# A change to a kernel

A Trainium2 kernel in Tile. Each change is traced through the code before it is run; then its result is given, and at the end why.

## The inputs

From the reference program:

~~~python
D_MODEL = 1024
BATCH = 1
SEQ = 512
DEPTH = 2
EPS = 1e-6
DA_HEADS = 8
DA_QK_DIM = 64
DA_V_DIM = 2 * DA_QK_DIM
DA_WIDTH = DA_HEADS * DA_V_DIM
Q_BLOCK = 128
ML_HEADS = 4
ML_QK_DIM = 128
ML_V_DIM = 256
ML_WIDTH = ML_HEADS * ML_V_DIM
ML_CHUNK = 128
CONV_WIDTH = 4
SG_GROUPS = 8
SG_CHUNK = 128
SG_WIDTH = 2 * D_MODEL
SG_GROUP_DIM = SG_WIDTH // SG_GROUPS
EVEN_SIZES = (
    DA_HEADS * 2 * DA_QK_DIM,
    DA_HEADS * 2 * DA_QK_DIM,
    DA_WIDTH,
    DA_WIDTH,
    2 * ML_HEADS * ML_QK_DIM,
    ML_WIDTH,
    ML_HEADS,
    ML_HEADS,
    ML_WIDTH,
    ML_WIDTH,
)
EVEN_IN = sum(EVEN_SIZES)
ODD_SIZES = (SG_WIDTH, SG_WIDTH, SG_WIDTH)
ODD_IN = sum(ODD_SIZES)
DEPTH_2 = 1
N_META = 16
CONV_WIDTH_2 = 3
D_CONV = D_MODEL
CONV_GROUPS = 16
SB_HEAD_DIM = 64
SB_HEADS = 16
D_ATTN = SB_HEADS * SB_HEAD_DIM
N_BRANCH = 2
D_IN = 3 * D_CONV + 3 * D_ATTN + N_BRANCH * D_MODEL
D_FF = 2816
RMS_EPS = 1e-6
_drawn_inputs = setup_inputs
def setup_inputs(seed=0):
    out = dict(first_inputs(seed))
    for name, value in second_inputs(seed + 1).items():
        if name != "x":
            out[name + "_2"] = value
    return out
def setup_inputs(seed=0):
    import zlib
    import numpy as np
    out = dict(_drawn_inputs(seed))
    spreads = {}
    factors = {'l0_b_igate': 64.0,
     'l0_conv_b': 3.16,
     'l0_lambda_q2': 5.565,
     'l0_lambda_k2': 27.493,
     'b_gate_2': 8.0,
     'l0_lambda_q1': 64.0,
     'l0_lambda_k1': 64.0}
    for name, (base, spread) in spreads.items():
        noise = np.random.default_rng([zlib.crc32(name.encode()), seed]).standard_normal(out[name].shape)
        drawn = base * np.exp(spread * noise) if base else spread * noise
        out[name] = __import__('jax').numpy.asarray(drawn.astype(out[name].dtype))
    for name, factor in factors.items():
        out[name] = (out[name] * factor).astype(out[name].dtype)
    return out
~~~

## The kernel

This version passes the check below. Parts that the changes do not touch are left out, as marked.

~~~python
import itertools
from contextlib import ExitStack
import concourse.bass as bass
import concourse.tile as tile
from concourse import mybir
from concourse._compat import with_exitstack
F32 = mybir.dt.float32
F32R = mybir.dt.float32r
BF16 = mybir.dt.bfloat16
AF = mybir.ActivationFunctionType
ALU = mybir.AluOpType
AX = mybir.AxisListType
PSUM = bass.MemoryType.PSUM
EPS = 1e-6
MARK = lambda n: None
NEG = -1.0e30
SET_LN_EXP = 6
SET_GELU = 11
SET_SIGMOID = 2
D = 1024
S = 512
KT = 8
META = 16
L2 = 528
Q0 = 12
NQ = 516
HQ = 258
FF = 2816
@with_exitstack
def kernel_body(ctx: ExitStack, tc: tile.TileContext, a, out):
    nc = tc.nc
    V, A, G, T = nc.vector, nc.scalar, nc.gpsimd, nc.tensor
    pp = ctx.enter_context(tc.tile_pool(name="pp", bufs=1, space=PSUM))
    dr = ctx.enter_context(tc.tile_pool(name="dr", bufs=1, space=bass.MemoryType.DRAM))
    const = ctx.enter_context(tc.tile_pool(name="const", bufs=1))
    xsp = ctx.enter_context(tc.tile_pool(name="xsp", bufs=18))
    wrp = ctx.enter_context(tc.tile_pool(name="wrp", bufs=3))
    wsp = ctx.enter_context(tc.tile_pool(name="wsp", bufs=3))
    nrm = ctx.enter_context(tc.tile_pool(name="nrm", bufs=1))
    def load_set(set_id):
        ins = mybir.InstLoadActFuncSet(
            name=nc.get_next_instruction_name(), act_func_set_id=set_id,
            engine=mybir.EngineType.Activation, ins=[], outs=[])
        tc.keep_in_program_order(A.add_instruction(ins))
    rings = {}
    def banks(**kinds):
        rings.clear()
        rings.update((kind, itertools.cycle(ids)) for kind, ids in kinds.items())
    def pst(kind, n=512, name="ps"):
        return pp.tile([128, n], F32, tag=f"b{next(rings[kind])}", name=name)
    banks(mm=(0, 1, 2), at=(3, 4, 5, 6, 7))
    def split(src, hi, lo):
        A.copy(hi, src)
        V.tensor_tensor(lo, src, hi.bitcast(F32), op=ALU.subtract)
    def split_scaled(src, sc, hi, lo):
        A.activation(hi, src, AF.Copy, scale=sc)
        V.scalar_tensor_tensor(lo, src, sc, hi.bitcast(F32), op0=ALU.mult, op1=ALU.subtract)
    def load_w(w, k0, nk, c0, ncol):
        raw = wrp.tile([128, nk, ncol], F32, tag="wraw", name="wraw")
        nc.sync.dma_start(raw, w[k0 * 128:(k0 + nk) * 128, c0:c0 + ncol].rearrange("(k p) c -> p k c", p=128))
        return raw
    def split_w(raw, pool=None, tag=""):
        pool = pool or wsp
        sh = list(raw.shape)
        hi = pool.tile(sh, F32R, tag="whi" + tag, name="whi")
        lo = pool.tile(sh, F32R, tag="wlo" + tag, name="wlo")
        split(raw, hi, lo)
        return hi, lo
    def mm3(ps, ah, al, bh, bl, first, last, **kw):
        T.matmul(ps, lhsT=ah, rhs=bh, start=first, stop=False, **kw)
        T.matmul(ps, lhsT=ah, rhs=bl, start=False, stop=False, **kw)
        T.matmul(ps, lhsT=al, rhs=bh, start=False, stop=last, **kw)
    def w_cols(w, c0, n):
        for c in range(c0, c0 + n, 128):
            yield split_w(load_w(w, 0, KT, c, 128))
    def proj(wt, xs, c0, n):
        ps = pst("mm", n)
        wh, wl = wt
        for k in range(KT):
            mm3(ps, wh[:, k, :], wl[:, k, :], xs[k][0][:, c0:c0 + n], xs[k][1][:, c0:c0 + n], k == 0, k == KT - 1)
        return ps
    def ctile(shape, dt=F32, name="c"):
        return const.tile(shape, dt, tag=name, name=name)
    MARK('init')
    load_set(SET_LN_EXP)
    ones = ctile([128, 128], name="ones")
    G.memset(ones, 1.0)
    ident = ctile([128, 128], name="ident")
    G.affine_select(ident, ones, pattern=[[1, 128]], compare_op=ALU.is_equal, fill=0.0, base=0, channel_multiplier=-1)
    identb = ctile([128, 128], BF16, name="identb")
    A.copy(identb, ident)
    epsc = ctile([128, 1], name="epsc")
    G.memset(epsc, EPS)
    def mask(name, n, base, cm, step, op, fill):
        m = ctile([128, n], BF16, name=name)
        f = new_acc()[:, :n]
        G.memset(f, 0.0)
        G.affine_select(f, f, pattern=[[step, n]], compare_op=op, fill=fill, base=base, channel_multiplier=cm)
        A.copy(m, f)
        return m
# ... lines 101 to 106 left out
    CUTS = (0, 42, 115, 213)
# ... lines 108 to 113 left out
    def load_params(rows, c0, n, eng):
        for nm, m in vecs:
            if c0 <= col0[nm] < c0 + n:
                src = a[nm]
                if len(src.shape) == 3:
                    src = src.rearrange("o k c -> (o k) c")
                src = src.rearrange("k (r c) -> (k r) c" if len(src.shape) == 2 else "(r c) -> r c", c=128)
                r = col0[nm] - c0
                eng.dma_start(rows[r:r + m, :], src)
    def put_params(rows, c0, n):
        ps = pst("at", 128, "ps_p")
        T.transpose(ps[:, :n], rows[:n, :], ident[:n, :n])
        V.tensor_copy(pcol[:, c0:c0 + n], ps[:, :n])
    def pv(name, i):
        c = col0[name] + i
        return pcol[:, c:c + 1]
    hd = dr.tile([KT, 128, L2], F32, name="hd")
    h = [None] * KT
    def new_h(pool):
        for i in range(KT):
            h[i] = pool.tile([128, L2], F32, tag=f"h{i}", name=f"h{i}")
    def load_h(pool, c0, n):
        new_h(pool)
        for i in range(KT):
            nc.sync.dma_start(h[i][:, c0:c0 + n], hd[i][:, c0:c0 + n])
    def save_h(i, c0, n):
        nc.sync.dma_start(hd[i][:, c0:c0 + n], h[i][:, c0:c0 + n])
    def new_xs():
        return (xsp.tile([128, L2], F32R, tag="xs", name="xh"), xsp.tile([128, L2], F32R, tag="xs", name="xl"))
    def square_into(acc, src, c, first, add):
        if first:
            A.activation(acc[:, c], src, AF.Square)
        else:
            tag = "sq" if add is V else "sp"
            sq = nrm.tile([128, 272], F32, tag=tag, name="sq", bufs=2)[:, :c.stop - c.start]
            A.activation(sq, src, AF.Square)
            add.tensor_tensor(acc[:, c], acc[:, c], sq, op=ALU.add)
    def make_xs(i, x_, gname, c0, c, acc):
        hs = h[i][:, c0 + c.start:c0 + c.stop]
        split_scaled(hs, pv(gname, i), x_[0][:, c], x_[1][:, c])
        square_into(acc, hs, c, i == 0, G)
    def rsqrt_rows(ps, dst, width):
        A.activation(dst, ps, AF.Ln, scale=1.0 / width, bias=epsc[:ps.shape[0], 0:1])
        A.activation(dst, dst, AF.Exp, scale=-0.5)
    def new_acc():
        return nrm.tile([128, L2], F32, tag="acc", name="acc", bufs=2)
    def stats_bc(acc, r, width, cuts, kind="at"):
        for c in cuts:
            ps = pst(kind, c.stop - c.start, "ps_st")
            T.matmul(ps, lhsT=ones, rhs=acc[:, c], start=True, stop=True)
            rsqrt_rows(ps, r[:, c], width)
    def stats_tok(acc, r, width, ts):
        ps = pst("at", 4, "ps_rt")
        for t in ts:
            T.matmul(ps[:, t:t + 1], lhsT=acc[:, t * 128:(t + 1) * 128], rhs=ones[:, 0:1], start=True, stop=True)
        c = slice(ts[0], ts[-1] + 1)
        rsqrt_rows(ps[:, c], r[:, c], width)
    def new_rb():
        return nrm.tile([128, L2], F32, tag="rbc", name="rbc", bufs=2)
    def new_rt():
        return nrm.tile([128, 4], F32, tag="rtok", name="rtok")
    def sigmoid_exp(d, pool, tag, bufs, n):
        s = pool.tile([128, n], F32, tag=tag, name="sg", bufs=bufs)
        V.tensor_scalar(s, d, -80.0, None, op0=ALU.max)
        A.activation(s, s, AF.Exp, scale=-1.0)
        A.activation(s, s, AF.Ln, bias=1.0)
        A.activation(s, s, AF.Exp, scale=-1.0)
        return s
    def evac_y(ps, yt, acc, i, c, gname):
        A.activation(yt[:, c], ps, AF.Copy, scale=pv(gname, i))
        for o in range(c.start, c.stop, 272):
            e = min(o + 272, c.stop)
            square_into(acc, ps[:, o - c.start:e - c.start], slice(o, e), i == 0, V)
    def post_norm(yo, acc, r, c, hc0, then):
        stats_bc(acc, r, D, [c], "pn")
        for i in range(KT):
            (G if i % 4 == 3 else V).tensor_tensor(yo[i][:, c], yo[i][:, c], r[:, c], op=ALU.mult)
            hs = h[i][:, hc0 + c.start:hc0 + c.stop]
            V.tensor_tensor(hs, hs, yo[i][:, c], op=ALU.add)
            then(i)
    HALVES = (slice(0, 256), slice(256, 512))
    def out_proj(w, y, new_y, hp, yo, acc, gname, groups, order, done, ahead=0):
        HOLD = 8
        end = len(groups) - 1
        state = [None] * len(groups)
        held = []
        def mms(gi, j, m, wh, wl, yh, yl, c):
            mc = slice(m * 128, (m + 1) * 128)
            mm3(state[gi][0][m][:, c], wh[:, mc], wl[:, mc], yh[:, c], yl[:, c], j == 0, j == 15,
                skip_group_check=gi == end)
        def step(gi, j):
            m0, ids = groups[gi]
            n = len(ids)
            if j == 0:
                state[gi] = [[pp.tile([128, S], F32, tag=f"b{b}", name="ps_o") for b in ids], None]
# ... lines 209 to 211 left out
            if keep or j % nk == 0:
                state[gi][1] = split_w(load_w(w, k, nk, m0 * 128, n * 128), hp if keep else None,
                                       f"{j}" if keep else "")
            wh, wl = (x_[:, 0 if keep else j % nk, :] for x_ in state[gi][1])
            if keep:
                yh, yl = hp.tile([128, S], F32R, tag=f"yh{j}", name="yh"), new_y(F32R)
# ... lines 218 to 240 left out
    m_qs = mask("m_qs", 128, 0, 1, -1, ALU.is_ge, NEG)
    nlam = ctile([128, 1], name="nlam")
    da_g = ctile([128, 1], name="da_g")
    gif = ctile([4, 2], name="gif")
    wif = nrm.tile([128, 272], F32, tag="sp", name="wif", bufs=2)[:, :KT * 8].rearrange("p (k c) -> p k c", k=KT)
    sp = tc.alloc_tile_pool(name="start", bufs=1)
    rb, rt = new_rb(), new_rt()
    prow = [sp.tile([128, 128], F32, tag=f"prow{i}", name=f"prow{i}") for i in range(2)]
    xt = [sp.tile([128, D], F32, tag=f"xt{t}", name=f"xt{t}") for t in range(4)]
# ... lines 250 to 260 left out
    ps = pst("at", 128, "ps_p")
    T.transpose(ps[:, :KT], prow[1][:KT, :], ident[:KT, :KT])
    V.tensor_copy(pg, ps[:, :KT])
    xs = [new_xs() for _ in range(KT)]
    ss = sp.tile([128, 4], F32, tag="ss", name="ss")
    hdt = hd.rearrange("k p c -> p k c")
    for t in range(4):
        c = slice(t * 128, (t + 1) * 128)
        sqx = sp.tile([128, D], F32, tag="sqx", name="sqx")
        A.activation(sqx, xt[t], AF.Square, accum_out=ss[:, t:t + 1])
        rsqrt_rows(ss[:, t:t + 1], rt[:, t:t + 1], D)
        hs = sp.tile([128, KT, 128], F32, tag="hs", name="hs", bufs=2)
        for j in range(2):
            ps = pst("at", S, "ps_x")
            for i in range(4):
                T.transpose(ps[:, i * 128:(i + 1) * 128], xt[t][:, (4 * j + i) * 128:(4 * j + i + 1) * 128], ident)
            for i in range(4):
                split_scaled(ps[:, i * 128:(i + 1) * 128], pg[:, 4 * j + i:4 * j + i + 1],
# ... lines 279 to 281 left out
    ps = pst("at", S, "ps_rb")
    for t in range(4):
        dg = sp.tile([128, 128], F32, tag="dg", name="dg", bufs=2)
        G.tensor_scalar(dg, ident, rt[:, t:t + 1], None, op0=ALU.mult)
        T.matmul(ps[:, t * 128:(t + 1) * 128], lhsT=ones, rhs=dg, start=True, stop=True)
    rb = rb[:, :S]
    A.copy(rb, ps)
    put_params(prow[0], 0, CUTS[1])
    sp.release()
    def tok_proj(w, c0, xs, raw=None):
        halves = [split_w(raw[k // 4] if raw else load_w(w, k, 4, c0, 256)) for k in (0, 4)]
        for t in range(4):
            ps = pst("mm", 256, "ps_v")
            for k in range(KT):
                wh, wl = halves[k // 4]
                c = slice(t * 128, (t + 1) * 128)
                mm3(ps, xs[k][0][:, c], xs[k][1][:, c], wh[:, k % 4, :], wl[:, k % 4, :], k == 0, k == KT - 1)
            yield t, ps
    w = a["l0_w_in"]
    with ExitStack() as l0:
        yp = l0.enter_context(tc.tile_pool(name="y0", bufs=16, reuse_waits="tile"))
        y = {}
        def new_y(dt=F32):
            return yp.tile([128, S], dt, tag="y", name="y")
        lp = tc.alloc_tile_pool(name="ml", bufs=1, reuse_waits="tile")
        def lt(tag, bufs=1, n=S, dt=F32, p=128, name=None):
            return lp.tile([p, n] if isinstance(n, int) else [p] + list(n), dt, tag=tag, name=name or tag, bufs=bufs)
        def v_proj(c0):
            vh = lt("vh", 2, (4, 256), F32R)
            vl = lt("vl", 2, (4, 256), F32R)
            for t, ps in tok_proj(w, c0, xs):
                split_scaled(ps, rt[:, t:t + 1], vh[:, t, :], vl[:, t, :])
            return vh, vl
        def silu_gate(ps):
            z = lt("t", 2)
            V.tensor_tensor(z, ps, rb, op=ALU.mult)
            sg = sigmoid_exp(z, lp, "sg", 3, S)
            G.tensor_tensor(sg, sg, z, op=ALU.mult)
            return sg
        MARK('ML')
        banks(mm=(0, 1), st=(2, 3), cs=(4,), nd=(5, 6), at=(7,))
# ... lines 323 to 325 left out
        G.affine_select(selc, selc, pattern=[[1, 4], [0, 128]], compare_op=ALU.is_equal, fill=0.0, base=0,
                        channel_multiplier=-1)
# ... lines 328 to 331 left out
        G.affine_select(mf, mf, pattern=[[0, 4], [1, 128]], compare_op=ALU.is_ge, fill=-NEG, base=0,
                        channel_multiplier=-1)
# ... lines 334 to 340 left out
        ps = pst("st", S, "ps_g")
        for k in range(KT):
            mm3(ps[:36], wifh[:, k, :], wifl[:, k, :], xs[k][0][:, :S], xs[k][1][:, :S], k == 0, k == KT - 1)
        gr = []
        for i in range(2):
            t_ = lt(("zs", "zg")[i], p=4)
            V.tensor_tensor(t_, ps[32 * i:32 * i + 4, :], rb[0:4, :], op=ALU.mult)
            V.tensor_scalar(t_, t_, gif[:, i:i + 1], None, op0=ALU.add)
            gr.append(t_)
        ig, fg = gr
        lf = lt("so", p=4)
        A.activation(lf, fg, AF.Abs)
        A.activation(lf, lf, AF.Exp, scale=-1.0)
        A.activation(lf, lf, AF.Ln, bias=1.0)
        V.scalar_tensor_tensor(lf, fg, 0.0, lf, op0=ALU.min, op1=ALU.subtract)
        em, mrow, iw = lt("nt", p=4), lt("st", p=4), lt("dm", p=4)
# ... lines 357 to 362 left out
        V.tensor_tensor(ig, ig, em, op=ALU.subtract)
        for c in range(4):
# ... lines 365 to 368 left out
            V.tensor_tensor(mpv[:, c + 1:c + 2], em[:, e:e + 1], mrow[:, e:e + 1], op=ALU.add)
            A.activation(iw[:, cs], mrow[:, cs], AF.Exp, scale=-1.0, bias=mpv[:, c:c + 1])
        mrh, mrl = lt("mrh", p=4, dt=F32R), lt("mrl", p=4, dt=F32R)
        split(mrow, mrh, mrl)
        V.tensor_tensor(em, em, mrow, op=ALU.add)
        V.tensor_scalar(em, em, -80.0, None, op0=ALU.max)
        A.activation(em, em, AF.Exp, scale=-1.0)
        ps = pst("at", 64, "ps_ac").rearrange("p (i a b) -> p i a b", i=4, a=4)
        for i, src in enumerate((ig, em, iw)):
            for c in range(4):
                T.transpose(ps[:, i, c, :], src[:, c * 128:(c + 1) * 128], ident[:4, :4])
        ends = iw.rearrange("p (c l) -> p c l", c=4)[:, :, 127]
        for hd_ in range(4):
            T.matmul(ps[:, 3, hd_, :], lhsT=selc[:, hd_, :], rhs=ends, start=True, stop=True)
        cols = lt("cols", n=(4, 4, 4))
        V.tensor_copy(cols, ps)
        acol, ecol, dec = (cols[:, i] for i in (0, 1, 3))
        icol = lt("icol", n=(4, 4))
        V.tensor_scalar(icol, cols[:, 2], 128.0 ** -0.5, None, op0=ALU.mult)
        VW = 258
        vbuf = [[lt(f"v{i}{p}", n=(4, VW), dt=F32R) for p in "hl"] for i in range(2)]
        for vh, vl in vbuf:
            for x_ in (vh, vl):
                G.memset(x_[:, :, 256:].bitcast(F32), 0.0)
            A.copy(vh[:, :, 256:257], ones[:, :4].rearrange("p (a b) -> p a b", a=4))
        def qk_proj(c0, ti, nm):
            ps = proj(next(w_cols(w, c0, 128)), xs, 0, S)
# ... lines 396 to 399 left out
            for tp in range(1, 4):
                V.scalar_tensor_tensor(cv[:, tp:], t_[:, :S - tp], pv("l0_conv_w", (3 - tp) * 8 + ti),
                                       cv[:, tp:], op0=ALU.mult, op1=ALU.add)
            sg = sigmoid_exp(cv, lp, "sg", 2, S)
            G.tensor_tensor(cv, cv, sg, op=ALU.mult)
            th, tl = lt(nm + "h", 2, dt=F32R), lt(nm + "l", 2, dt=F32R)
            split(cv, th, tl)
            return th, tl, cv
        def others():
            for c0, c1 in zip(CUTS[1:], CUTS[2:]):
                rows = new_acc()[:, :128]
                load_params(rows, c0, c1 - c0, nc.sync)
                put_params(rows, c0, c1 - c0)
            V.tensor_scalar(da_g, pv("l0_da_head_g", 0), 1.0 - (0.8 - 0.6), None, op0=ALU.mult)
            hm = new_rb()[:, :KT * META].rearrange("p (a b) -> p a b", a=KT)
            for j in range(2):
# ... lines 416 to 418 left out
                for i in range(4):
                    T.transpose(ps[:, i, :], mt[:, i * 128:(i + 1) * 128], ident[:META, :META])
                V.tensor_copy(hm[:, 4 * j:4 * j + 4, :], ps)
            nc.sync.dma_start(hdt[:, :, :META], hm)
# ... lines 423 to 427 left out
            V.tensor_reduce(lamr[:, 0:2], la[:, 256:384].rearrange("p (a b) -> p a b", a=2), op=ALU.add, axis=AX.X)
            A.activation(lamr[:, 0:2], lamr[:, 0:2], AF.Exp)
            V.tensor_tensor(lamr[:, 2:3], lamr[:, 0:1], lamr[:, 1:2], op=ALU.subtract)
            V.tensor_scalar(lamr[:, 3:4], lamr[:, 2:3], 0.8 - 0.6, -1.0, op0=ALU.add, op1=ALU.mult)
            ps = pst("at", 4, "ps_lam")
            T.matmul(ps[:, 0:1], lhsT=ones[0:1, :], rhs=lamr[:, 3:4], start=True, stop=True)
            V.tensor_copy(nlam, ps[:, 0:1])
        def sig_(e):
            A.activation(e, e, AF.Exp, scale=-1.0)
            A.activation(e, e, AF.Ln, bias=1.0)
            A.activation(e, e, AF.Exp, scale=-1.0)
        for hd_ in range(4):
            vh, vl = vbuf[hd_ % 2]
            for t, ps in tok_proj(w, 5120 + 256 * hd_, xs, None if hd_ else wv0):
                split_scaled(ps, rt[:, t:t + 1], vh[:, t, :256], vl[:, t, :256])
            qh, ql, _ = qk_proj(4096 + 128 * hd_, hd_, "q")
            kh, kl, kf = qk_proj(4608 + 128 * hd_, 4 + hd_, "k")
            ps = pst("st", S, "ps_bc")
            for i, src in enumerate((mrh, mrl)):
                T.matmul(ps, lhsT=sel[:, hd_, :], rhs=src, start=i == 0, stop=False)
            T.matmul(ps, lhsT=identb, rhs=m_st.rearrange("p a b -> p (a b)"), start=False, stop=True)
            dm = lt("dm", 1)
            for c in range(4):
                cs = slice(c * 128, (c + 1) * 128)
                A.activation(dm[:, cs], ps[:, cs], AF.Exp, scale=-1.0, bias=acol[:, c, hd_:hd_ + 1])
            ps = pst("st", S, "ps_st")
            for c in range(4):
                cs = slice(c * 128, (c + 1) * 128)
                mm3(ps[:, cs], kh[:, cs], kl[:, cs], qh[:, cs], ql[:, cs], True, True)
            st_ = lt("st", 1)
            V.scalar_tensor_tensor(st_, ps, 128.0 ** -0.5, dm, op0=ALU.mult, op1=ALU.mult)
# ... lines 459 to 461 left out
            for c in range(3):
                T.transpose(ps[:, c, :], kf[:, c * 128:(c + 1) * 128], ident)
            kwh, kwl = lt("kwh", n=(3, 128), dt=F32R), lt("kwl", n=(3, 128), dt=F32R)
            for c in range(3):
                split_scaled(ps[:, c, :], dm[:, c * 128 + 127:c * 128 + 128], kwh[:, c, :], kwl[:, c, :])
            nt = lt("nt", 1, (4, VW))
            cprev = None
            for c in range(4):
                cs = slice(c * 128, (c + 1) * 128)
                pi = pst("nd", VW, "ps_i")
                mm3(pi, sth[:, cs], stl[:, cs], vh[:, c, :], vl[:, c, :], True, True)
                A.copy(nt[:, c, :], pi)
                if c > 0:
                    px = pst("nd", VW, "ps_x")
                    mm3(px, qh[:, cs], ql[:, cs], ch, cl, True, True)
                    V.scalar_tensor_tensor(nt[:, c, :], px, icol[:, c, hd_:hd_ + 1], nt[:, c, :], op0=ALU.mult, op1=ALU.add)
                if c < 3:
                    pc = pst("cs", VW, "ps_c")
                    mm3(pc, kwh[:, c, :], kwl[:, c, :], vh[:, c, :], vl[:, c, :], True, True)
                    cf = lt("cf", 2, VW)
                    if c == 0:
                        V.tensor_copy(cf, pc)
                    else:
                        V.scalar_tensor_tensor(cf, cprev, dec[:, hd_, c:c + 1], pc, op0=ALU.mult, op1=ALU.add)
                    ch, cl = lt("ch", 2, VW, F32R), lt("cl", 2, VW, F32R)
                    split(cf, ch, cl)
                    cprev = cf
            rd = lt("rd", 2, (3, 4))
            den = nt[:, :, 256]
            V.tensor_scalar(rd[:, 0], den, -1.0, None, op0=ALU.mult)
            V.tensor_tensor(rd[:, 0], rd[:, 0], den, op=ALU.max)
            V.tensor_tensor(rd[:, 0], rd[:, 0], ecol[:, :, hd_], op=ALU.max)
            V.reciprocal(rd[:, 0], rd[:, 0])
            so = lt("so", 1, (4, 256))
            for t, ps in tok_proj(w, 6152 + 256 * hd_, xs):
                V.tensor_scalar(so[:, t, :], ps, rt[:, t:t + 1], -80.0, op0=ALU.mult, op1=ALU.max)
            sig_(so)
            for c in range(4):
                V.scalar_tensor_tensor(so[:, c, :], nt[:, c, :256], rd[:, 0, c:c + 1], so[:, c, :], op0=ALU.mult, op1=ALU.mult)
                A.activation(nt[:, c, :256], so[:, c, :], AF.Square, accum_out=rd[:, 1, c:c + 1])
            rsqrt_rows(rd[:, 1], rd[:, 1], 256)
            zs, zg = lt("zs", 1, (4, 256)), lt("zg", 1, (4, 256))
            for t, ps in tok_proj(w, 7176 + 256 * hd_, xs):
                V.tensor_scalar(zs[:, t, :], ps, rt[:, t:t + 1], None, op0=ALU.mult)
                V.tensor_scalar(zg[:, t, :], zs[:, t, :], -80.0, None, op0=ALU.max)
            sig_(zg)
            G.tensor_tensor(zs, zs, zg, op=ALU.mult)
            for c in range(4):
                V.scalar_tensor_tensor(so[:, c, :], so[:, c, :], rd[:, 1, c:c + 1], zs[:, c, :], op0=ALU.mult, op1=ALU.mult)
            for m in range(2):
                ps = pst("at", S, "ps_y")
                for c in range(4):
                    T.transpose(ps[:, c * 128:(c + 1) * 128], so[:, c, m * 128:(m + 1) * 128], ident)
                y[8 + 2 * hd_ + m] = new_y()
                A.activation(y[8 + 2 * hd_ + m], ps, AF.Copy, scale=pv("l0_ml_head_g", m))
            if hd_ == 1:
                others()
        MARK('DA')
        lp.release()
        lp = tc.alloc_tile_pool(name="da", bufs=1, reuse_waits="tile")
        banks(mm=(0, 1), po=(2,), sc=(3, 4, 5), pt=(6, 7))
        streams = {nm: w_cols(w, base, D) for nm, base in (("q", 0), ("k", 1024), ("z", 3072))}
        for hd_ in range(8):
            j = hd_ % 2
            qk = {}
            for nm in "qk":
                ps = proj(next(streams[nm]), xs, 0, S)
                t_ = lt("t", 2)
                V.tensor_tensor(t_, ps, rb, op=ALU.mult)
                th, tl = lt(nm + "h", 2, dt=F32R), lt(nm + "l", 2, dt=F32R)
                split_scaled(t_, 0.125 if nm == "q" else 1.0, th, tl)
                qk[nm] = th, tl
            if j == 0:
                vh, vl = v_proj(2048 + 128 * hd_)
            qh, ql = qk["q"]
            kh, kl = qk["k"]
            po = pst("po", S, "ps_oT")
            for qb in range(4):
                n = (qb + 1) * 128
                qs = slice(qb * 128, n)
                sm = lt("sm", 8, 6)
                es = []
                for c in range(2):
                    pr = slice(64 * c, 64 * c + 64)
                    ps = pst("sc", S, "ps_s")
                    mm3(ps[:, :n], qh[pr, qs], ql[pr, qs], kh[pr, :n], kl[pr, :n], True, False)
                    T.matmul(ps[:, qs], lhsT=identb, rhs=m_qs, start=False, stop=True)
                    V.tensor_reduce(sm[:, c:c + 1], ps[:, :n], op=ALU.max, axis=AX.X, negate=True)
                    e = lt(("cv", "dm")[c], 3)
                    A.activation(e[:, :n], ps[:, :n], AF.Exp, bias=sm[:, c:c + 1], accum_out=sm[:, 2 + c:3 + c])
                    es.append(e)
                V.reciprocal(sm[:, 4:6], sm[:, 2:4])
                dg = lt("dg", 3, 128)
                G.tensor_scalar(dg, ident, sm[:, 4:5], None, op0=ALU.mult)
                V.tensor_scalar(sm[:, 5:6], sm[:, 5:6], sm[:, 2:3], nlam, op0=ALU.mult, op1=ALU.mult)
                V.scalar_tensor_tensor(es[0][:, :n], es[1][:, :n], sm[:, 5:6], es[0][:, :n],
                                       op0=ALU.mult, op1=ALU.add)
                pt = pst("pt", S, "ps_aT")
                for s in range(qb + 1):
                    ss = slice(s * 128, (s + 1) * 128)
                    T.matmul(pt[:, ss], lhsT=es[0][:, ss], rhs=dg, start=True, stop=True)
                ah, al = lt("sth", 3, dt=F32R), lt("stl", 3, dt=F32R)
                split(pt[:, :n], ah[:, :n], al[:, :n])
                for s in range(qb + 1):
                    vc = slice(128 * j, 128 * j + 128)
                    ss = slice(s * 128, (s + 1) * 128)
                    mm3(po[:, qs], vh[:, s, vc], vl[:, s, vc], ah[:, ss], al[:, ss], s == 0, s == qb)
            o_ = y[hd_] = new_y()
            V.tensor_copy(o_, po)
            sq = lt("sq", 2)
            A.activation(sq, o_, AF.Square)
            ps = pst("pt", S, "ps_n")
            T.matmul(ps, lhsT=ones, rhs=sq, start=True, stop=True)
            rsqrt_rows(ps, sq, 128)
            V.scalar_tensor_tensor(o_, o_, da_g, sq, op0=ALU.mult, op1=ALU.mult)
            sg = silu_gate(proj(next(streams["z"]), xs, 0, S))
            V.tensor_tensor(o_, o_, sg, op=ALU.mult)
        lp.release()
        MARK('L0out')
        with tc.tile_pool(name="h1", bufs=1, reuse_waits="tile") as hp:
            load_h(hp, META, S)
            yo = [hp.tile([128, S], F32, tag=f"yo{i}", name=f"yo{i}") for i in range(KT)]
            acc, acc2 = new_acc(), new_acc()
            rn, rb, rt = new_rb(), new_rb(), new_rt()
            xs = []
            def done(c):
                if not xs:
                    xs.extend(new_xs() for _ in range(KT))
                banks(at=(0,), pn=(1,))
                post_norm(yo, acc, rn, c, META, lambda i: make_xs(i, xs[i], "l1_pre_g", META, c, acc2))
                for i in range(KT):
                    save_h(i, META + c.start, c.stop - c.start)
                stats_bc(acc2, rb, D, [c])
                stats_tok(acc2, rt, D, range(c.start // 128, c.stop // 128))
            out_proj(a["l0_w_out"], y, new_y, hp, yo, acc, "l0_post_g", ((0, (0, 1)), (2, (2, 3)), (4, (4, 5, 6, 7))),
                     [*range(8, 16), *range(8)], done, 12)
    MARK('L1')
    w = a["l1_w_in"]
    rb = rb[:, :S]
    banks(mm=(2, 3, 4, 5, 6, 7), at=(0, 1))
    load_set(SET_GELU)
    with ExitStack() as l1:
        yp = l1.enter_context(tc.tile_pool(name="y1", bufs=16))
        y = {}
        def new_y(dt=F32):
            return yp.tile([128, S], dt, tag="y", name="y")
        with tc.tile_pool(name="l1", bufs=1) as lp:
            def lt(tag, bufs=1, n=S, dt=F32, p=128, name=None):
                return lp.tile([p, n] if isinstance(n, int) else [p] + list(n), dt, tag=tag, name=name or tag, bufs=bufs)
            gv = [lt(f"gv{g}", 1, (4, 256)) for g in range(8)]
            ssq = lt("ssq", 1, (4, 8))
            for g in range(8):
                for t, ps in tok_proj(w, 2048 + 256 * g, xs):
                    A.activation(gv[g][:, t, :], ps, AF.Gelu_apprx_tanh, scale=rt[:, t:t + 1])
                    sqd = lt("sqd", 2, 256)
                    A.activation(sqd, gv[g][:, t, :], AF.Square, accum_out=ssq[:, t, g:g + 1])
            triu = lt("triu", 1, 128)
            G.affine_select(triu, ones, pattern=[[1, 128]], compare_op=ALU.is_ge, fill=0.0, base=0, channel_multiplier=-1)
            brow = lt("brow", 1, 1024, p=1)
            G.dma_start(brow, a["l1_b_spatial"].rearrange("(o g) t -> o (g t)", o=1))
            bsp = lt("bsp", 1, (8, 128))
            for i in range(2):
                ps = pst("at", S, "ps_b")
                T.matmul(ps, lhsT=ones[0:1, :], rhs=brow[:, i * 512:(i + 1) * 512], start=True, stop=True)
                A.copy(bsp[:, i * 4:(i + 1) * 4, :].rearrange("p a b -> p (a b)"), ps)
            rv = lt("rv", 1, 4)
            V.tensor_reduce(rv, ssq, op=ALU.add, axis=AX.X)
            load_set(SET_LN_EXP)
            rsqrt_rows(rv, rv, 2048)
            load_set(SET_GELU)
            MARK('L1b')
            banks(mm=(2, 3, 4), at=(0, 1, 5, 6, 7))
            for g in range(8):
                wsr = lt("wsr", 2, 128)
                G.dma_start(wsr, a["l1_w_spatial"][g])
                ps = pst("at", 128, "ps_ws")
                T.transpose(ps, wsr, ident)
                wm = lt("wm", 2, 128)
                V.tensor_tensor(wm, ps, triu, op=ALU.mult)
# ... lines 641 to 645 left out
                for m in range(2):
                    ps = pst("at", S, "ps_vs").rearrange("p (a b) -> p a b", a=4)
                    vh, vl = lt("vh", 2, (4, 128), F32R), lt("vl", 2, (4, 128), F32R)
                    for t in range(4):
                        vc = slice(m * 128, (m + 1) * 128)
                        split_scaled(gv[g][:, t, vc], rv[:, t:t + 1], vh[:, t, :], vl[:, t, :])
                        mm3(ps[:, t, :], vh[:, t, :], vl[:, t, :], wmh, wml, True, True)
                    t_ = lt("vs", 4, (4, 128))
                    V.scalar_tensor_tensor(t_, ps, pv("l1_sg_norm_g", 2 * g + m),
# ... lines 655 to 662 left out
                for m in range(2):
                    ps = proj(next(zw), xs, 0, S)
                    z, th = lt("z", 2), lt("th", 2)
                    V.tensor_tensor(z, ps, rb, op=ALU.mult)
                    A.activation(th, z, AF.Tanh, scale=0.5)
                    V.scalar_tensor_tensor(th, th, 1.0, z, op0=ALU.add, op1=ALU.mult)
                    y[2 * g + m] = new_y()
                    V.scalar_tensor_tensor(y[2 * g + m], th, 0.5, vs[m], op0=ALU.mult, op1=ALU.mult)
        MARK('L1out')
        load_set(SET_LN_EXP)
        with tc.tile_pool(name="h2", bufs=1, reuse_waits="tile") as hp:
            load_h(hp, 0, L2)
            yo = [hp.tile([128, S], F32, tag=f"yo{i}", name=f"yo{i}") for i in range(KT)]
# ... lines 676 to 678 left out
            def done(c):
                if not xs:
                    xs.extend(new_xs() for _ in range(KT))
                banks(at=(0,), pn=(1,))
                c2 = slice(c.start + META if c.start else 0, c.stop + META)
                post_norm(yo, acc, rn, c, META, lambda i: make_xs(i, xs[i], "g_pre_mix_2", 0, c2, acc2))
                for i in range(KT):
                    save_h(i, c2.start, c2.stop - c2.start)
                stats_bc(acc2, rb, D, [c2])
            out_proj(a["l1_w_out"], y, new_y, hp, yo, acc, "l1_post_g", ((0, (0, 1, 5, 6)), (4, (2, 3, 4, 7))), range(16), done)
    w = a["w_in_2"][0]
    with ExitStack() as b2:
        my = b2.enter_context(tc.tile_pool(name="my", bufs=1, reuse_waits="tile"))
        banks(mm=(2, 3, 4, 5, 6, 7), at=(0, 1))
        def proj2(wt, xs, c0, hn):
            return [proj(wt, xs, c0, hn), proj(wt, xs, c0 + hn, hn)]
        def evac_r(pss, c0, hn, dst):
            for i, ps in enumerate(pss):
                V.tensor_tensor(dst[:, i * hn:(i + 1) * hn], ps, rb[:, c0 + i * hn:c0 + (i + 1) * hn], op=ALU.mult)
        def tt(tag, bufs):
            return my.tile([128, L2], F32, tag=tag, name=tag, bufs=bufs)
        MARK('MXatt')
        def ring(tag, dt=F32):
            return my.tile([128, NQ], dt, tag=tag, name=tag, bufs=KT)
        of, yc = [], []
        mx = tc.alloc_tile_pool(name="mxa", bufs=1, reuse_waits="tile")
        def mt_(tag, bufs=1, n=S, dt=F32, p=128):
            return mx.tile([p, n] if isinstance(n, int) else [p] + list(n), dt, tag=tag, name=tag, bufs=bufs)
        MR = 48
# ... lines 708 to 719 left out
        ps = pst("at", 1, "ps_rm")
        T.matmul(ps[:MR, :], lhsT=accm, rhs=ones[:, 0:1], start=True, stop=True)
        rtm = mt_("rtm", 1, 1)
        rsqrt_rows(ps[:MR, :], rtm[:MR, :], D)
        tri = mt_("tri", 1, 128, F32R)
        triq = mt_("triq", 1, MR, F32R, MR)
# ... lines 726 to 746 left out
        G.affine_select(fq, fq, pattern=[[0, 2], [1, 4]], compare_op=ALU.is_gt, fill=NEG, base=Q0,
                        channel_multiplier=-1)
# ... lines 749 to 756 left out
        def values(g):
            ws = [split_w(load_w(w, k, 4, 5120 + 256 * g, 256)) for k in (0, 4)]
            for t in range(5):
                ps = pst("mm", 256, "ps_v")
                mr = 128 if t < 4 else MR
                for k in range(KT):
# ... lines 763 to 766 left out
                    else:
                        xh, xl = (x_[:, k, :] for x_ in xsm)
                    mm3(ps[:mr], xh, xl, wh[:, k % 4, :], wl[:, k % 4, :], k == 0, k == KT - 1)
                if t < 4:
                    for j in range(2):
                        vh, vl = (x_[:, t, 0::2, :] for x_ in vbuf[(2 * g + j) % 3])
                        split_scaled(ps[:, 128 * j:128 * j + 128].rearrange("p (b d) -> p b d", b=2),
                                     rt[:, t:t + 1], vh, vl)
                else:
                    for hh in range(2):
                        r = slice(32 * hh, 32 * hh + META)
                        vh, vl = (x_[r, :].rearrange("p (a b d) -> p a b d", a=2, b=2)[:, :, hh, :]
                                  for x_ in vm[g % 2])
                        split_scaled(ps[r, :].rearrange("p (a b d) -> p a b d", a=2, b=2)[:, :, hh, :],
                                     rtm[r, :], vh, vl)
        kw = dict(skip_group_check=True)
        def soft(ps, p=128, n=S):
            V.tensor_scalar(ps, ps, 80.0, None, op0=ALU.min)
            e = mt_("e", 4)[:p, :n]
            A.activation(e, ps, AF.Exp)
            A.activation(e, e, AF.Ln, bias=1.0)
            eh, el = mt_("eh", 4, S, F32R)[:p, :n], mt_("el", 4, S, F32R)[:p, :n]
            V.tensor_copy(eh, e)
            V.tensor_tensor(el, e, eh.bitcast(F32), op=ALU.subtract)
            return e, eh, el
        def weights(ps, p=128, n=S):
            a_ = mt_("aw", 1)[:p, :n]
            A.activation(a_, ps, AF.Exp)
            ah, al = mt_("ah", 2, S, F32R)[:p, :n], mt_("al", 2, S, F32R)[:p, :n]
            split(a_, ah, al)
            return ah, al
        def minus(ps, m_, sp, c0, n):
            for x_ in sp:
                T.matmul(ps, lhsT=m_, rhs=x_[:, c0:c0 + n], start=False, stop=False, **kw)
        kw_, qw_, bw, cw, hw = (w_cols(w, o, D) for o in (4096, 3072, 0, 1024, 2048))
        two = []
        for m in range(KT):
# ... lines 804 to 813 left out
            if m == 0:
                banks(mm=(2, 3, 4), zm=(0,), z2=(1,), po=(5,), ab=(6, 7))
            vh, vl = vbuf[m % 3]
            for x_, y_ in zip(km[m % 4], (kh, kl)):
                for hh in range(2):
# ... lines 819 to 822 left out
            def scores(ps, hh, b, start):
                pr = slice(64 * hh, 64 * hh + 64)
                ks = slice(META + 128 * b, META + 128 * b + 128)
                qs = slice(4 + 128 * b, NQ)
                if hh == 1 and b == 2:
                    mm3(ps, *k2[m % 2], qh[:, qs], ql[:, qs], start, False, **kw)
                else:
                    mm3(ps, kh[pr, ks], kl[pr, ks], qh[pr, qs], ql[pr, qs], start, False, **kw)
                T.matmul(ps[:, :128], lhsT=identb, rhs=m_st, start=False, stop=True, **kw)
            ms = slice(128 * (m % 2), 128 * (m % 2) + 128)
            vmh, vml = (x_[:, ms] for x_ in vm[m // 2 % 2])
            pm = pst("zm", S, "ps_zm")
            mm3(pm[:MR], *km[m % 4], qh[:, 4:], ql[:, 4:], True, True, **kw)
            pc = pst("z2", S, "ps_z2")
            scores(pc[:, :256], 0, 2, True)
# ... lines 838 to 841 left out
            po_first = [True]
            po = None
            def pv_(n0, a_, c0, hh, b):
                for l_, r_ in ((vh, 0), (vh, 1), (vl, 0)):
                    T.matmul(po[:, n0:], lhsT=l_[:, b, hh:hh + 2, :].rearrange("p a d -> p (a d)"), rhs=a_[r_][:, c0:c0 + S - n0], start=po_first[0],
                             stop=False, **kw)
                    po_first[0] = False
            for hh in range(2):
# ... lines 850 to 874 left out
                ab = weights(ps)
                if po is None:
                    po = pst("po", S, "ps_o")
                pv_(384, ab, 384, hh, 3)
                pv_(128, ab, 0, hh, 1)
# ... lines 880 to 884 left out
            am = weights(pm[:MR], MR)
            mm3(po, vmh, vml, *am, False, True, **kw)
            of.append(ring("of"))
            A.copy(of[m][:, 4:], po)
            two.append((*km[m % 4], qh[:, :4], ql[:, :4], vmh, vml))
            if m % 2:
                pm = pst("zm", 8, "ps_zq")
                for j, t_ in enumerate(two):
                    mm3(pm[:MR, 4 * j:4 * j + 4], *t_[:4], j == 0, False, **kw)
                T.matmul(pm[:MR], lhsT=identb[:MR, :MR], rhs=m_qm.rearrange("p a b -> p (a b)"), start=False,
                         stop=True, **kw)
                _, emh, eml = soft(pm[:MR], MR, 8)
                minus(pm[:MR], triq, (emh, eml), 0, 8)
                ah, al = weights(pm[:MR], MR, 8)
                pq = pst("po", 8, "ps_oq")
                for j, t_ in enumerate(two):
                    c = slice(4 * j, 4 * j + 4)
                    mm3(pq[:, c], *t_[4:], ah[:, c], al[:, c], True, True)
                    A.copy(of[m - 1 + j][:, :4], pq[:, c])
                two = []
# ... lines 905 to 908 left out
            G.tensor_tensor(cc, cc, hc, op=ALU.mult)
            V.tensor_scalar(hc, cc, pv("conv_w_mix_2", 16 + m), None, op0=ALU.mult)
            for tp in (1, 2):
                V.scalar_tensor_tensor(hc[:, tp:], cc[:, :NQ - tp], pv("conv_w_mix_2", (2 - tp) * 8 + m), hc[:, tp:],
# ... lines 913 to 918 left out
        mx = tc.alloc_tile_pool(name="mx", bufs=1, reuse_waits="tile")
        part = [mx.tile([128, NQ], F32, tag=f"part{i}", name=f"part{i}") for i in range(KT)]
        def split_into(tag, src, spare=False):
            for i, x_ in enumerate(src):
                hi = mx.tile([128, NQ], F32R, tag="hi", name="hi", bufs=16)
                if spare and i == 0:
                    lo = mx.tile([128, NQ], F32R, tag="spare" + tag, name="lo")
                else:
                    lo = ring(tag, F32R)
                split(x_, hi, lo)
                yield hi, lo
        ot, yc = list(split_into("of", of, True)), list(split_into("yc", yc, True))
        def gated(gate_c0, bi, wp, src, emit):
            gw = w_cols(w, gate_c0, D)
            pw = w_cols(wp, 0, D)
            for m in range(KT):
                gt = tt("t1", 2)[:, :NQ]
                evac_r(proj2(next(gw), xs, Q0, HQ), Q0, HQ, gt)
                A.activation(gt, gt, AF.Sigmoid, bias=pv("b_gate_2", bi * 8 + m))
                emit(m, proj2(next(pw), src, 0, HQ), gt)
        def emit_attn(m, pss, sg):
            for i, ps in enumerate(pss):
                V.tensor_tensor(part[m][:, i * HQ:(i + 1) * HQ], ps, sg[:, i * HQ:(i + 1) * HQ], op=ALU.mult)
        def emit_conv(m, pss, sg):
            for i, ps in enumerate(pss):
                s_ = slice(i * HQ, (i + 1) * HQ)
                V.tensor_tensor(sg[:, s_], ps, sg[:, s_], op=ALU.mult)
            G.tensor_tensor(part[m], part[m], sg, op=ALU.add)
        load_set(SET_SIGMOID)
        MARK('MXpa')
# ... lines 949 to 953 left out
        mo = tc.alloc_tile_pool(name="mo", bufs=1, reuse_waits="tile")
        mg = list(split_into("of", part))
        yo = [mx.tile([128, NQ], F32, tag=f"part{i}", name=f"yo{i}") for i in range(KT)]
# ... lines 957 to 963 left out
        HM = 5
# ... lines 965 to 986 left out
    with ExitStack() as ff:
        fp = ff.enter_context(tc.tile_pool(name="fp", bufs=2))
        act = [fp.tile([128, S], F32, tag=f"act{i}", name=f"act{i}", bufs=1) for i in range(22)]
        gpb = fp.tile([128, D], F32, tag="gpb", name="gpb", bufs=1)
        wu = a["w_up_gate_2"][0]
        uw, gw = w_cols(wu, 0, FF), w_cols(wu, FF, FF)
        for m in range(22):
            wt = next(uw)
            u = fp.tile([128, NQ], F32, tag="u", name="u")
# ... lines 996 to 998 left out
            cv = fp.tile([128, S], F32, tag="cv", name="cv")
            V.tensor_scalar(cv, u[:, 4:], pv("conv_w_ffn_2", 44 + m), None, op0=ALU.mult)
            for tp in (1, 2):
                V.scalar_tensor_tensor(cv, u[:, 4 - tp:NQ - tp], pv("conv_w_ffn_2", (2 - tp) * 22 + m), cv,
# ... lines 1003 to 1009 left out
        ht = [fp.tile([128, D], F32, tag=f"ht{t}", name=f"ht{t}", bufs=1) for t in range(4)]
        for i in range(KT):
            hl = fp.tile([128, S], F32, tag="hl", name="hl")
            G.dma_start(hl, hd[i][:, META:])
            ps = pst("at", S, "ps_h")
            for t in range(4):
                T.transpose(ps[:, t * 128:(t + 1) * 128], hl[:, t * 128:(t + 1) * 128], ident)
            for t in range(4):
                V.tensor_copy(ht[t][:, i * 128:(i + 1) * 128], ps[:, t * 128:(t + 1) * 128])
        for i in range(2):
            grow = fp.tile([128, S], F32, tag="u", name="grow")
            G.dma_start(grow[0:1, :S], a["g_post_ffn_2"][:, i * 512:(i + 1) * 512])
            ps = pst("at", S, "ps_gb")
            T.matmul(ps, lhsT=ones[0:1, :], rhs=grow[0:1, :S], start=True, stop=True)
            A.copy(gpb[:, i * 512:(i + 1) * 512], ps)
        MARK('FFdn')
        load_set(SET_LN_EXP)
        wd = a["w_down_2"][0]
        pss = [[pp.tile([128, S], F32, tag=f"b{(2 + 2 * t + i) % 8}", name="ps_d") for i in range(2)] for t in range(4)]
        def down(k, t, ah, al, wh, wl):
            for i in range(2):
                cs = slice(i * 512, (i + 1) * 512)
                mm3(pss[t][i], ah[:, t * 128:(t + 1) * 128], al[:, t * 128:(t + 1) * 128], wh[:, cs], wl[:, cs],
                    k == 0, k == 21)
# ... lines 1034 to 1044 left out
        for t in range(4):
            for k, *ops in held:
                down(k, t, *ops)
            sq = fp.tile([128, S], F32, tag="sqd", name="sq")
            ss = fp.tile([128, 3], F32, tag="ss", name="ss")
# ... lines 1050 to 1053 left out
            for i in range(2):
                cs = slice(i * 512, (i + 1) * 512)
                o_ = fp.tile([128, S], F32, tag="u", name="o_")
# ... lines 1057 to 1059 left out
_INS = [
# ... lines 1061 to 1066 left out
def kernel(**inputs):
# ... lines 1068 to 1072 left out
    for name in _INS:
        arr = _np.ascontiguousarray(inputs[name])
        arrays[f"in_{name}_dram"] = arr
        aps[name] = nc.dram_tensor(f"in_{name}_dram", arr.shape, mybir.dt.from_np(arr.dtype), kind="ExternalInput").ap()
    out = nc.dram_tensor("out_0_dram", (1, S, D), F32, kind="ExternalOutput").ap()
# ... lines 1078 to 1082 left out
~~~

## The check

Each version is built for the chip and then run in the instruction-level simulator with its race detector on. The run must end, and the outputs must be finite and agree with the reference within bounds. A version can fail by a data race, a semaphore race, a deadlock, NaN or inf, wrong values, a read of memory that it has not written, or a refusal by the build. The simulator fills memory that was never written with NaN and refuses most reads of bytes that still belong to an earlier tile. Tile gives a tile its slot at its first write; tiles of one tag take their slots in the order in which the code first writes them, while other ready work may be reordered; a deadlock over slots is found when the kernel is built.

## Change 1, to the kernel above

~~~diff
--- before.py
+++ after.py
@@ -536,10 +536,12 @@
             qh, ql = qk["q"]
             kh, kl = qk["k"]
             po = pst("po", S, "ps_oT")
+            ls = lt("ls", 2, (5, 4))
+            sq, on = lt("sq", 2, 128), lt("on", 2)
             for qb in range(4):
                 n = (qb + 1) * 128
                 qs = slice(qb * 128, n)
-                sm = lt("sm", 8, 6)
+                sm = lt("sm", 8, 4)
                 es = []
                 for c in range(2):
                     pr = slice(64 * c, 64 * c + 64)
@@ -548,34 +550,36 @@
                     T.matmul(ps[:, qs], lhsT=identb, rhs=m_qs, start=False, stop=True)
                     V.tensor_reduce(sm[:, c:c + 1], ps[:, :n], op=ALU.max, axis=AX.X, negate=True)
                     e = lt(("cv", "dm")[c], 3)
-                    A.activation(e[:, :n], ps[:, :n], AF.Exp, bias=sm[:, c:c + 1], accum_out=sm[:, 2 + c:3 + c])
+                    A.activation(e[:, :n], ps[:, :n], AF.Exp, bias=sm[:, c:c + 1], accum_out=ls[:, c, qb:qb + 1])
                     es.append(e)
-                V.reciprocal(sm[:, 4:6], sm[:, 2:4])
-                dg = lt("dg", 3, 128)
-                G.tensor_scalar(dg, ident, sm[:, 4:5], None, op0=ALU.mult)
-                V.tensor_scalar(sm[:, 5:6], sm[:, 5:6], sm[:, 2:3], nlam, op0=ALU.mult, op1=ALU.mult)
-                V.scalar_tensor_tensor(es[0][:, :n], es[1][:, :n], sm[:, 5:6], es[0][:, :n],
+                V.reciprocal(sm[:, 2:3], ls[:, 1, qb:qb + 1])
+                V.tensor_scalar(sm[:, 3:4], sm[:, 2:3], ls[:, 0, qb:qb + 1], nlam, op0=ALU.mult, op1=ALU.mult)
+                V.scalar_tensor_tensor(es[0][:, :n], es[1][:, :n], sm[:, 3:4], es[0][:, :n],
                                        op0=ALU.mult, op1=ALU.add)
                 pt = pst("pt", S, "ps_aT")
                 for s in range(qb + 1):
                     ss = slice(s * 128, (s + 1) * 128)
-                    T.matmul(pt[:, ss], lhsT=es[0][:, ss], rhs=dg, start=True, stop=True)
+                    T.transpose(pt[:, ss], es[0][:, ss], ident)
                 ah, al = lt("sth", 3, dt=F32R), lt("stl", 3, dt=F32R)
                 split(pt[:, :n], ah[:, :n], al[:, :n])
                 for s in range(qb + 1):
                     vc = slice(128 * j, 128 * j + 128)
                     ss = slice(s * 128, (s + 1) * 128)
-                    mm3(po[:, qs], vh[:, s, vc], vl[:, s, vc], ah[:, ss], al[:, ss], s == 0, s == qb)
-            o_ = y[hd_] = new_y()
-            V.tensor_copy(o_, po)
-            sq = lt("sq", 2)
-            A.activation(sq, o_, AF.Square)
-            ps = pst("pt", S, "ps_n")
-            T.matmul(ps, lhsT=ones, rhs=sq, start=True, stop=True)
-            rsqrt_rows(ps, sq, 128)
-            V.scalar_tensor_tensor(o_, o_, da_g, sq, op0=ALU.mult, op1=ALU.mult)
+                    mm3(po[:, qs], ah[:, ss], al[:, ss], vh[:, s, vc], vl[:, s, vc], s == 0, s == qb)
+                V.reciprocal(ls[:, 2, qb:qb + 1], ls[:, 0, qb:qb + 1])
+                A.activation(sq, po[:, qs], AF.Square, scale=ls[:, 2, qb:qb + 1], accum_out=ls[:, 3, qb:qb + 1])
+            rsqrt_rows(ls[:, 4], ls[:, 3], 128)
+            V.tensor_tensor(ls[:, 4], ls[:, 4], ls[:, 2], op=ALU.mult)
+            for qb in range(4):
+                qs = slice(qb * 128, (qb + 1) * 128)
+                V.tensor_scalar(on[:, qs], po[:, qs], ls[:, 4, qb:qb + 1], None, op0=ALU.mult)
             sg = silu_gate(proj(next(streams["z"]), xs, 0, S))
-            V.tensor_tensor(o_, o_, sg, op=ALU.mult)
+            ps = pst("pt", S, "ps_yT")
+            for qb in range(4):
+                qs = slice(qb * 128, (qb + 1) * 128)
+                T.transpose(ps[:, qs], on[:, qs], ident)
+            y[hd_] = new_y()
+            V.scalar_tensor_tensor(y[hd_], ps, da_g, sg, op0=ALU.mult, op1=ALU.mult)
         lp.release()
         MARK('L0out')
         with tc.tile_pool(name="h1", bufs=1, reuse_waits="tile") as hp:
~~~

### Trace

1. The diff, hunk by hunk.
 - After `po = pst("po", S, "ps_oT")`: new `ls` (tag "ls", 2 slots, [128,5,4]). `sq` moves up and shrinks to [128,128] (tag "sq", 2 slots). New `on` (tag "on", 2 slots, [128,512]). `sm` shrinks from 6 columns to 4.
 - The Exp row sums move from `sm[:, 2 + c]` to `ls[:, c, qb:qb+1]`.
 - `dg` and the one two-column reciprocal go. A reciprocal of `ls[:, 1]` into `sm[:, 2:3]` and a product into `sm[:, 3:4]` replace them.
 - The matmuls into `pt` (banks 6, 7) with `dg` become transposes with `ident`.
 - The value matmul into `po` (bank 2) swaps its operands.
 - Each qb now ends with a reciprocal into `ls[:, 2]` and a ScalarE Square of `po[:, qs]`.
 - After the loop: `rsqrt_rows`, a product in `ls[:, 4]`, four scaled copies to `on`, four transposes into a "pt" bank, and one VectorE write of `y[hd_]`. The ones-matmul `ps_n` and the SBUF copy `o_` go.

2. Algebra of the weights. Call the row sums l0 and l1. Before, the combined row was e0 + e1·(nlam·l0/l1), and `dg` divided by l0 during the transposing matmul. Now `sm[:, 2:3]` = 1/l1 and `sm[:, 3:4]` = (1/l1)·`ls[:, 0, qb]`·nlam, the same coefficient. Is the 1/l0 lost? `V.reciprocal(ls[:, 2, qb:qb + 1], ls[:, 0, qb:qb + 1])` supplies it, used both in the Square's `scale` and in `V.tensor_tensor(ls[:, 4], ls[:, 4], ls[:, 2], op=ALU.mult)`. Each row's largest e0 is exp(0) = 1, so l0 lies between 1 and 512, and likewise l1; the reciprocals stay finite.

3. Orientation of the value product. `T.transpose(pt[:, ss], es[0][:, ss], ident)` takes [query, key] to [key, query], all float32, so `ah[:, ss]` is [128 keys, 128 queries]. A matmul computes lhsT.T @ rhs, so `mm3(po[:, qs], ah[:, ss], al[:, ss], vh[:, s, vc], vl[:, s, vc], ...)` gives [query, dim]. At qb=0 there is one trip, start and stop both on s=0. At qb=2, s=0,1,2 with `qs`=256:384. At qb=3, n=512 and s runs 0..3. With j=1, `vc`=128:256 lies inside the 256 columns of `vh`. All three terms, hi·hi, hi·lo and lo·hi, remain. `po` therefore holds four [query, dim] blocks side by side.

4. Head norm. Summing along the free axis of `po[:, qs]` is now a sum over the 128 dims of one query. `A.activation(sq, po[:, qs], AF.Square, scale=ls[:, 2, ...], accum_out=ls[:, 3, ...])` yields the sum of (O/l0)²; the scale applies before the function. `rsqrt_rows(ls[:, 4], ls[:, 3], 128)` has source first and destination second in its signature `(ps, dst, width)`. Are the call's arguments reversed? The def is `def rsqrt_rows(ps, dst, width): A.activation(dst, ps, AF.Ln, ...)`, so the call as first quoted here would read row 4 and write row 3. The printed diff line must be read again: `+            rsqrt_rows(ls[:, 4], ls[:, 3], 128)`.

5. Following that line. With `ps`=`ls[:, 4]` and `dst`=`ls[:, 3]`, the first activation reads `ls[:, 4]` and overwrites the sums of squares. Who writes row 4 earlier? In the loop, row 0 and row 1 come from the Exp calls (`c` is 0 or 1), row 2 from the reciprocal, row 3 from the Square. No line writes row 4 before this point; its only writer is the later `V.tensor_tensor(ls[:, 4], ls[:, 4], ls[:, 2], ...)`, which also reads it first. The tile is fresh for each head from `lt("ls", 2, (5, 4))`, with no memset. The earlier call sites confirm the order: `rsqrt_rows(ps, r[:, c], width)` and the removed `rsqrt_rows(ps, sq, 128)` both put the source first. This is a read of 4 floats on each of 128 partitions that this tile never wrote.

6. What those bytes hold. The slot of `ls` is taken at its first write, the qb=0 Exp with `accum_out=ls[:, 0, 0:1]`. Row 4 is elements 16..19 of each partition, bytes 64..79 of the tile. For hd_=0 the "da" pool was allocated after `lp.release()` of the "ml" pool, so these bytes either still belong to an earlier tile or were never written. The simulator refuses the former and holds NaN in the latter. Does any dependency or earlier head fill them? hd_=0 is the first trip, so nothing in this pool has. No schedule changes this, since no writer exists ahead of the read in the code.

7. Same-bank traffic on `po`. ScalarE now reads `po[:, 0:128]` while TensorE is due to write `po[:, 128:256]` in bank 2. The Trainium skill's PSUM page states that two engines in one bank and quadrant at once raise a collision, even on disjoint columns. Tile serializes any same-bank pair of two engines within a tensor, so the qb=1 matmuls wait for the qb=0 Square. The `start` of qb=1 clears bits, not data (the same page), so the late `V.tensor_scalar(on[:, qs], po[:, qs], ...)` still finds block 0.

8. Slots and order. "pt" still alternates banks 6 and 7, five tiles a head, with `ps_yT` in place of `ps_n`. `ps_yT` is held until the last VectorE op, which needs `sg`; `sg` needs an "mm" bank, the "z" weights, and "t" and "sg" slots, none of which waits on a "pt" bank. `po` is released by the `on` copies, which wait on no later tile. `y[hd_]` is first written later in the head, with the ordinal among "y" tiles unchanged. No cycle appears in the printed lines.

9. Legality and space. `V.scalar_tensor_tensor(y[hd_], ps, da_g, sg, ...)` has one PSUM tensor, and `tensor_scalar` from `po` has one. The GpSimd use in this stretch goes away with `dg`. Bytes per partition: `dg` frees 3·512 and `sq` frees 2·1536, while `on` adds 2·2048 and `ls`, padded, 2·96; the total does not grow. The final layout holds as well: the transpose of `on` gives [dim, token], matching `da_g` and `sg`.

10. Weighing. The arithmetic would be right but for the swapped arguments of `rsqrt_rows`. The first fault met is at hd_=0: the Ln activation reads `ls[:, 4]`, unwritten in that tile, on every schedule. NaN or wrong values could only follow from that read, so they rank behind it. The forecast is a failure by a read of bytes never written or still another tile's.

Verdict before the run: it reads memory that it has not written, or goes out of bounds (chance of passing: 3 in 100).

### Result

The version read memory that it had not written, or went out of bounds.

~~~text
RuntimeError: Attempt to read data for sbuf tensor ls_3072 (id: 326) accessed memory that's potentially conflicting with
  - v0l_411 (line 308, id: 75)
~~~

## Trying a fix

Step 5 found it, and step 6 its first case. The refused tensor `ls_3072` (id 326) is head 0's `ls`; the conflicting `v0l_411` (line 308, id 75) is a `vbuf` tile of the released "ml" pool, whose bytes row 4 still covers. The call needs its arguments exchanged.

~~~diff
--- before.py
+++ after.py
@@ -569,5 +569,5 @@
                 V.reciprocal(ls[:, 2, qb:qb + 1], ls[:, 0, qb:qb + 1])
                 A.activation(sq, po[:, qs], AF.Square, scale=ls[:, 2, qb:qb + 1], accum_out=ls[:, 3, qb:qb + 1])
-            rsqrt_rows(ls[:, 4], ls[:, 3], 128)
+            rsqrt_rows(ls[:, 3], ls[:, 4], 128)
             V.tensor_tensor(ls[:, 4], ls[:, 4], ls[:, 2], op=ALU.mult)
             for qb in range(4):
~~~

Row 3 is complete after four Squares, and Ln now writes row 4 before Exp and the product read it. No tile, slot or engine changes, so the space total and slot order stay. What could still show is a fault hidden behind the refusal: the [query, dim] orientation, late reads of `po` after later starts, or rounding. Steps 2, 3, 4 and 7 support the arithmetic and ordering, so a pass is likely. Chance of passing: 92 in 100.

The patched version passed the check.

The pass confirms that with `rsqrt_rows(ls[:, 3], ls[:, 4], 128)` the refusal is gone and the outputs agree; the patched version was not run on a chip. This cures the fault: the sums are read and row 4 is written before the product. It gives up no part of the change. The other printed calls of `rsqrt_rows` put the source first, so none needs mending.

## Why change 1 failed

The rule that decides the case, from the check's text, is that most reads of bytes still belonging to an earlier tile are refused, as this one was. Giving `ls` a slot does not fill its rows.

Before the change the call was `rsqrt_rows(ps, sq, 128)`. Its source was the bank that the matmul with `ones` had just written, and its destination was the whole of `sq`, so nothing unwritten could be read.

A chip would be harmed, as the code shows: `ls[:, 4]` would keep stale bytes times 1/l0, and that product scales `on`, hence `y[hd_]`. Not run on a chip.

The trace in hindsight. The forecast was right. Steps 4 and 5 decided it: the argument order of `rsqrt_rows`, then the list of writers of the rows. Step 6 left two cases open, an earlier tile's bytes or bytes never written; the message settles the first.

Step 9 is false in "The GpSimd use in this stretch goes away with `dg`": `silu_gate`, still called there, issues `G.tensor_tensor(sg, sg, z, op=ALU.mult)`. Its byte counts hold: 4608 freed against 4288 added.

The patched version, which differs in that one call, also bears out steps 2, 3 and 7 in the simulator: the algebra, the swapped operands, and the order of accesses to the bank of `po`; and step 8 when it is built: the absence of a cycle.

To carry over. When a change routes a helper's input and output through rows of one new tile, match each argument to the helper's signature, and list the writer of every row before its first read.
